# A change to a kernel

A Trainium2 kernel in Tile. Each change is traced through the code before it is run; then its result is given, and at the end why.

## The inputs

From the reference program:

~~~python
D_MODEL = 1024
BATCH = 1
SEQ = 512
DEPTH = 2
NUM_META = 16
MIX_WIDTH = D_MODEL
ATTN_HEADS = D_MODEL // 256
QK_NOPE_DIM = 128
QK_ROPE_DIM = 64
V_HEAD_DIM = 128
Q_LORA_RANK = 3 * D_MODEL // 8
KV_LORA_RANK = D_MODEL // 4
ATTN_WIDTH = ATTN_HEADS * V_HEAD_DIM
ATTN_SCALE = 1.0 / math.sqrt(QK_NOPE_DIM + QK_ROPE_DIM)
ROPE_THETA = 10000.0
Q_BLOCK = 128
SSM_WIDTH = MIX_WIDTH - ATTN_WIDTH
SSM_GROUP = 16
SSM_GROUPS = SSM_WIDTH // SSM_GROUP
SSM_STATE = 64
SSM_CHUNK = 128
DT_MIN = 0.001
DT_MAX = 0.1
IN_WIDTH = Q_LORA_RANK + KV_LORA_RANK + QK_ROPE_DIM + SSM_WIDTH
FFN_HIDDEN = -(-8 * D_MODEL // (3 * 256)) * 256
RMS_EPS = 1e-6
kernel_name = "hymba_mla_s5_hybrid_block"
~~~

The reference program's inputs, by name, type and shape:

~~~text
x: float32 [1, 512, 1024]
meta_tokens: float32 [16, 1024]
norm_mix_g: float32 [2, 1024]
w_in: float32 [2, 1024, 1216]
q_norm_g: float32 [2, 384]
w_uq: float32 [2, 384, 768]
kv_norm_g: float32 [2, 256]
w_ukv: float32 [2, 256, 1024]
ssm_a_re: float32 [2, 32, 64]
ssm_a_im: float32 [2, 32, 64]
ssm_log_dt: float32 [2, 32]
ssm_b_re: float32 [2, 32, 64, 16]
ssm_b_im: float32 [2, 32, 64, 16]
ssm_c_re: float32 [2, 32, 16, 64]
ssm_c_im: float32 [2, 32, 16, 64]
ssm_d: float32 [2, 512]
w_glu: float32 [2, 512, 512]
attn_out_g: float32 [2, 512]
ssm_out_g: float32 [2, 512]
w_o: float32 [2, 1024, 1024]
norm_ffn_g: float32 [2, 1024]
w_gate: float32 [2, 1024, 2816]
w_up: float32 [2, 1024, 2816]
w_down: float32 [2, 2816, 1024]
final_norm_g: float32 [1024]
~~~

## The kernel

This version passes the check below. Parts that the changes do not touch are left out, as marked.

~~~python
import math
from contextlib import ExitStack
import numpy as np
import concourse.bass as bass
import concourse.tile as tile
from concourse import mybir
from concourse._compat import with_exitstack
F32 = mybir.dt.float32
F32R = mybir.dt.float32r
BF16 = mybir.dt.bfloat16
I32 = mybir.dt.int32
AF = mybir.ActivationFunctionType
# ... lines 13 to 15 left out
SEQ = 512
DEPTH = 2
NM = 16
L = SEQ + NM
HALF = L // 2
NH = 4
# ... lines 22 to 37 stand in the diff
for _n, _k in (("mix", 8), ("q", 3), ("kv", 2), ("attn", 4), ("ssm", 4), ("ffn", 8), ("d", 4)):
    GAIN[_n] = (_c, _k)
    _c += _k
GAINS_L = _c
GAINS = GAINS_L * DEPTH + 8
@with_exitstack
def trunk(ctx: ExitStack, tc: tile.TileContext, A, out, dbg=None):
    nc = tc.nc
# ... lines 46 to 63 stand in the diff
        return ps.tile([128, 2, 512], F32, tag="acc", name=name)
    def halves(ap):
        return ap.rearrange("p (a b) -> p a b", a=2)
    def pv(p):
        return p[:, :, 0:HALF]
    def dump(name, ap):
        if name in dbg:
            nc.sync.dma_start(dbg[name], ap)
    def tt(e, o, a, b, op):
        e.tensor_tensor(out=o, in0=a, in1=b, op=op)
    def mul(e, o, a, b):
        tt(e, o, a, b, ALU.mult)
    h = []
    for k in range(8):
        t = cp.tile([128, L], F32, name=f"h{k}")
        nc.sync.dma_start(t, A["hT"][:, k, :])
        h.append(t)
    cst = cp.tile([128, 386], F32, name="cst")
    nc.scalar.dma_start(cst, A["cst"])
    gains = cp.tile([128, GAINS], F32, name="gains")
    nc.scalar.dma_start(gains, A["gains"])
    ident, ones = cst[:, 0:128], cst[:, 128:256]
    sneg, spos = cst[:, 384:385], cst[:, 385:386]
    rope = cp.tile([128, 2 * L], F32, name="rope")
# ... lines 88 to 93 left out
    def gain(l, n, k):
        c, _ = GAIN[n]
        c += l * GAINS_L + k
        return gains[:, c:c + 1]
    def wload(src, lo_on=V):
        n = src.shape[-1]
        raw = wp.tile([128, WC], F32, tag="raw", name="raw", bufs=3)
        nc.sync.dma_start(raw[:, :n], src)
        hi = wp.tile([128, WC], F32R, tag="whi", name="whi")
        lo = wp.tile([128, WC], F32R, tag="wlo", name="wlo")
        S.copy(hi[:, :n], raw[:, :n])
        tt(lo_on, lo[:, :n], raw[:, :n], hi[:, :n].bitcast(F32), ALU.subtract)
        return hi, lo
# ... lines 107 to 115 left out
    def linear(xs, src, evac, lo_on=V, ms=None):
        K = len(xs)
        per = src.shape[-1] // (K * 128)
        late = None
        for c in range(src.shape[0]) if ms is None else ms:
            w = wload(src[c], lo_on)
            for i in range(per):
                acc = acc2()
                product(acc, w, i * K * 128, xs)
                if late is not None:
                    evac(*late)
                late = c * per + i, acc
                yield
        evac(*late)
        yield
    def run(g):
        for _ in g:
            pass
    def split(dst, src, scale=None):
        hi, lo = dst
        if scale is None:
            S.copy(hi, src)
            tt(V, lo, src, hi.bitcast(F32), ALU.subtract)
        else:
# ... lines 140 to 154 stand in the diff
        V.tensor_scalar(out=y.bitcast(I32), in0=t.bitcast(I32), scalar1=-1, scalar2=0x5F3759DF, op0=ALU.mult, op1=ALU.add)
        for _ in range(3):
            mul(V, t, y, y)
# ... lines 158 to 165 stand in the diff
        S.activation(halves(row), acc[0:1, :, 0:HALF], AF.Copy, scale=1.0 / n, bias=eps)
        w = np_.tile([NC, 3 * CT], F32, tag="nw", name="nw", bufs=2)
        m, y, t = (w[:, i * CT:(i + 1) * CT] for i in range(3))
        nc.sync.dma_start(m, row)
        rsqrt(y, t, m)
# ... lines 171 to 177 stand in the diff
            nc.sync.dma_start(cols[:, 1:5], d[:, 16:L].rearrange("a (i p) -> p (a i)", p=128))
        return r
# ... lines 180 to 189 stand in the diff
        def rnd(o, x, c):
            E.tensor_scalar(out=o, in0=x, scalar1=c, scalar2=MAGIC, op0=ALU.mult, op1=ALU.add)
            E.tensor_scalar(out=o, in0=o, scalar1=-MAGIC, scalar2=None, op0=ALU.add)
        def stt(o, a, s, b, op0, op1):
            E.scalar_tensor_tensor(out=o, in0=a, scalar=s, in1=b, op0=op0, op1=op1)
        def exp(o, x):
            n, r, s = small("n"), small("r"), small("s")
            xc = small("xc")
            E.tensor_scalar(out=xc, in0=x, scalar1=-87.0, scalar2=88.0, op0=ALU.max, op1=ALU.min)
            rnd(n, xc, 1.4426950408889634)
            stt(r, n, -0.693359375, xc, ALU.mult, ALU.add)
            stt(r, n, 2.12194440e-4, r, ALU.mult, ALU.add)
# ... lines 202 to 208 stand in the diff
            stt(o, s, 1.0, e.bitcast(F32), ALU.add, ALU.mult)
        dt, mag, x, th = small("dt"), small("mag"), small("x"), small("th")
        exp(dt, ldt)
        yield
        mul(E, x, lr, dt)
        exp(mag, x)
        yield
        mul(E, th, li, dt)
        k, r, z, s, c = (small(n) for n in ("k", "r", "z", "s", "c"))
        rnd(k, th, 2.0 / math.pi)
# ... lines 219 to 230 left out
        yield
        m, am, b = small("m"), small("am"), small("b")
        rnd(m, k, 0.25)
        stt(m, m, -4.0, k, ALU.mult, ALU.add)
        stt(am, m, -1.0, m, ALU.mult, ALU.max)
        E.tensor_scalar(out=b, in0=am, scalar1=-1.0, scalar2=2.0, op0=ALU.mult, op1=ALU.add)
        mul(E, b, b, m)
        E.tensor_scalar(out=am, in0=am, scalar1=-1.0, scalar2=1.0, op0=ALU.mult, op1=ALU.add)
        cs, sn, t = small("cs"), small("sn"), small("t")
        mul(E, cs, am, c)
        mul(E, t, b, s)
        tt(E, cs, cs, t, ALU.subtract)
        mul(E, sn, am, s)
# ... lines 244 to 256 stand in the diff
            t1 = tq[:, 0:n]
            dr, di, ar, ai = re[:, d:d + n], im[:, d:d + n], re[:, a0:a0 + n], im[:, a0:a0 + n]
            mul(E, dr, ar, br)
            mul(E, t1, ai, bi)
            tt(E, dr, dr, t1, ALU.subtract)
            mul(E, di, ar, bi)
            mul(E, t1, ai, br)
            tt(E, di, di, t1, ALU.add)
        cmul(pr, pi, 2, 1, 1, pr[:, 1], pi[:, 1])
        cmul(pr, pi, 3, 2, 1, pr[:, 2], pi[:, 2])
        cmul(pr, pi, 5, 4, 1, pr[:, 4], pi[:, 4])
        yield
        nr, den, u = small("nr"), small("den"), small("u")
        CR, CI = small("CR"), small("CI")
        ni = pi[:, 1]
        E.tensor_scalar(out=nr, in0=pr[:, 1], scalar1=-1.0, scalar2=None, op0=ALU.add)
        mul(E, den, lr, lr)
        mul(E, u, li, li)
        tt(E, den, den, u, ALU.add)
        V.reciprocal(out=den, in_=den)
        mul(E, CR, nr, lr)
        mul(E, u, ni, li)
        tt(E, CR, CR, u, ALU.add)
        mul(E, CR, CR, den)
        mul(E, CI, ni, lr)
# ... lines 282 to 293 stand in the diff
            S.activation(pir[:, j], pi[:, 7 - j], AF.Copy, scale=sneg)
        S.activation(pr, pr, AF.Copy, scale=spos)
        S.activation(pi, pi, AF.Copy, scale=-1.0)
        yield
        mag8 = cp.tile([128, NL], F32, tag="mag8", name="mag8", bufs=DEPTH)
        mul(E, mag8, mag, mag)
        mul(E, mag8, mag8, mag8)
        mul(E, mag8, mag8, mag8)
        def square(dr, di, ar, ai):
            q = small("q")
            mul(E, q, ai, ai)
            mul(E, dr, ar, ar)
            tt(E, dr, dr, q, ALU.subtract)
            stt(di, ar, 2.0, ai, ALU.mult, ALU.mult)
        def power2(a, n):
            for i in range(n):
                b2 = small("e0"), small("e1")
# ... lines 311 to 318 stand in the diff
        E.tensor_scalar(out=a[1], in0=a[1], scalar1=sneg, scalar2=None, op0=ALU.mult)
        for x, n in ((lo, 3), (hi, 4)):
            E.memset(x[0][:, 0], 1.0)
# ... lines 322 to 330 left out
            yield
        prm["mag8", l] = mag8
        prm.update(prr=prr, pir=pir, CR=CRk, CIn=CIn, CIp=CIp, prs=pr, pim=pi, lo=lo, hi=hi)
    def prep_tables(l, q, ea, eb):
        gs = slice(q * 8, q * 8 + 8)
        def big(ap, ax, n):
            return ap[:, :, gs].rearrange("p t g -> p g t").unsqueeze(ax).to_broadcast([128, 8, 9, 8])
        hi = [big(x, 3, 9) for x in prm["hi"]]
        lo = [big(x, 2, 8) for x in prm["lo"]]
# ... lines 340 to 346 stand in the diff
            nc.sync.dma_start(dst[:, x * 8 * TW:(x + 1) * 8 * TW], t)
            yield
        mats["tab", l, q] = dst
# ... lines 350 to 356 stand in the diff
            return ap[:, gs].unsqueeze(2).to_broadcast([128, 4, HC])
        bb1, bb2, t = (raw[:, i * 64:(i + 1) * 64].rearrange("p (g h) -> p g h", g=4) for i in (4, 5, 6))
        for o, x, y, ci in ((bb1, b1, b2, "CIn"), (bb2, b2, b1, "CIp")):
            mul(ea, o, x, bh(prm["CR"]))
            mul(ea, t, y, bh(prm[ci]))
            tt(ea, o, o, t, ALU.add)
        yield
        def power(E, dst, tmp, x1, x2, p1, p2, n):
            def bt(ap):
                return ap.unsqueeze(2).to_broadcast([128, 4, n, HC])
            def bp(ap):
                return ap[:, :, gs].rearrange("p t g -> p g t").unsqueeze(3).to_broadcast([128, 4, n, HC])
            mul(E, dst, bt(x1), bp(p1))
# ... lines 370 to 387 stand in the diff
        mats["c8", l, u] = dst
# ... lines 389 to 395 stand in the diff
        mats["k", l, u] = dst
        yield
    def prep(l, ea, eb):
        yield from prep_small(l)
        for q in range(4):
            yield from prep_quarter(l, q, ea, eb)
    def prep_quarter(l, q, ea, eb):
        yield from prep_tables(l, q, ea, eb)
        for u in range(2):
            yield from prep_mats(l, q * 2 + u, ea, eb)
# ... lines 406 to 412 stand in the diff
                split((x[:, 0], x[:, 1]), h[k], gain(self.l, self.n, k))
                self.xs.append(x)
            self.sq.add(h[k])
        def R(self):
# ... lines 417 to 511 stand in the diff
                S.copy(sw[b * 32:(b + 1) * 32], src[(b ^ 1) * 32:((b ^ 1) + 1) * 32])
            mul(V, src, src, rcos)
            mul(V, sw, sw, rsin)
            tt(V, src, src, sw, ALU.add)
            split((dst[:, 0], dst[:, 1]), src)
        ud = [dp.tile([CT, 128, NC], F32, name=f"ud{l}_{q}") for q in range(4)]
# ... lines 518 to 529 stand in the diff
            tt(V, halves(t), pv(acc), halves(R()), ALU.mult)
            if m == 6:
                rope_to(kr, t)
                return
            if m < 6:
                i, xs2, sq, g = m - 4, ckv, sqkv, "kv"
            else:
# ... lines 537 to 588 stand in the diff
            Pw, off = wide("P"), 0
            for i in range(5):
                n, w = (16 if i == 0 else 128), ends[i]
                acc = acc2("sc")
                spans = [(0, 0, max(256, w))] if i < 4 else [(0, 0, HALF), (1, HALF, HALF)]
                qs = slice(tt0[i], tt0[i] + 128)
                for a, s0, sn in spans:
                    o, ks = acc[:, a, 0:sn], slice(s0, s0 + sn)
                    for j, (qi, ki) in enumerate(((0, 0), (0, 1), (1, 0))):
                        T.matmul(o, qn[hd][:, qi, qs], kn[hd][:, ki, ks], start=j == 0, stop=False)
                        T.matmul(o, qr[hd // 2][rows, qi, qs], kr[rows, ki, ks], start=False,
                                 stop=j == 2 and i == 4 and a == 0)
                dg = acc[:, 0, 0:16] if i == 0 else acc[:, 0, w - 128:w] if i < 4 else acc[:, 1, 136:264]
                mw = 16 if i == 0 else 128
                T.matmul(dg, identb, maskb[:, 0:mw], start=False, stop=True)
                sv = acc[0:n, 0, 0:w] if i < 4 else acc[0:n, :, 0:HALF]
                Pi = Pw[:, off:off + w]
                off += w
                po = Pi[0:n, 0:w] if i < 4 else halves(Pi)[0:n]
                st3 = np_.tile([128, 4], F32, tag="st", name="st")
                V.tensor_reduce(out=st3[0:n, 0:1], in_=sv, axis=AX.X if i < 4 else AX.XY, op=ALU.max)
                V.tensor_scalar(out=st3[0:n, 1:2], in0=st3[0:n, 0:1], scalar1=-SCALE, scalar2=None, op0=ALU.mult)
                S.activation(po, sv, AF.Exp, bias=st3[0:n, 1:2], scale=SCALE, accum_out=st3[0:n, 2:3])
                V.reciprocal(out=st3[0:n, 3:4], in_=st3[0:n, 2:3])
                V.tensor_scalar(out=Pi[0:n, 0:w], in0=Pi[0:n, 0:w], scalar1=st3[0:n, 3:4], scalar2=None, op0=ALU.mult)
                Ps.append(Pi)
                yield
        def values(hd, Ps):
            tiles = [pair("PT") for _ in range(4)]
            PT = [tiles[0], tiles[1], tiles[2], tiles[3], tiles[3]]
# ... lines 619 to 621 left out
            for j in range(5):
                sn, s0 = (16 if j == 0 else 128), tt0[j]
                pt = acc2("ptr")
                for i in range(j, 5):
                    n = 16 if i == 0 else 128
                    o = pt[0:sn, 1, 256:272] if i == 0 else pt[0:sn, (i - 1) // 2, ((i - 1) % 2) * 128:((i - 1) % 2) * 128 + 128]
                    T.transpose(o, Ps[i][0:n, s0:s0 + sn], ident[0:n, 0:n])
                x = PT[j]
                def part(c0, c1, src):
                    n = src.shape[0]
                    v = (lambda ap: ap) if len(src.shape) == 2 else halves
                    split((v(x[0:n, 0, c0:c1]), v(x[0:n, 1, c0:c1])), src)
                if j < 2:
                    part(0, 512, pt[0:sn, :, 0:256])
                    if j == 0:
                        part(512, 528, pt[0:sn, 1, 256:272])
# ... lines 638 to 644 left out
                yield
            acc = acc2("pvo")
            for a in range(2):
                js = range(3) if a == 0 else range(5)
                for j in js:
                    sn = 16 if j == 0 else 128
# ... lines 651 to 688 stand in the diff
            if not Ra:
                Ra.append(rnorm(sqa.acc, 512))
            t = single("wo")
            tt(V, halves(t), pv(acc), halves(Ra[0]), ALU.mult)
            tt(P, h[m], h[m], t, ALU.add)
        Rs = []
        def ev_ssm(m, acc):
            if not Rs:
                Rs.append(rnorm(sqs.acc, 512, 16 * EPS))
            t = single("wo")
            tt(V, halves(t), pv(acc), halves(Rs[0]), ALU.mult)
            hv = h[m].rearrange("p (c j) -> p j c", j=CT)
# ... lines 701 to 709 stand in the diff
        R2 = []
        def ev_up(i, ga, ua, hid):
            if not R2:
                R2.append(single("R2"))
                S.activation(R2[0], nf.R(), AF.Copy, scale=0.5)
            gt = wide("g")
            g, th = gt[:, 0:L], gt[:, L:2 * L]
            tt(V, halves(g), pv(ga), halves(nf.R()), ALU.mult)
            S.activation(th, g, AF.Tanh, scale=0.5)
            V.scalar_tensor_tensor(out=g, in0=th, scalar=1.0, in1=g, op0=ALU.add, op1=ALU.mult)
            tt(V, halves(th), pv(ua), halves(R2[0]), ALU.mult)
            mul(V, g, g, th)
# ... lines 722 to 727 stand in the diff
            last = t0 + ph == NHT
            for i in range(t0, t0 + ph):
# ... lines 730 to 735 stand in the diff
                ev_up(i, ga, ua, hid)
                step(nxt, 2)
            for m in range(8):
                w = wload(A["w_down"][l, m][:, t0 * 128:(t0 + ph) * 128])
                acc = acc2("da")
                product(acc, w, 0, hid)
                tt(V, halves(h[m]), pv(acc), halves(h[m]), ALU.add)
                if last:
# ... lines 744 to 749 stand in the diff
    for k in range(8):
        norms_in[0].add(k)
    for l in range(DEPTH):
        layer(l, norms_in[l], norms_in[l + 1], prep(l + 1, P, P) if l + 1 < DEPTH else iter(()))
    sq = norms_in[DEPTH].sq
    acc = acc2("nacc")
    for a in range(2):
        T.matmul(acc[:, a, 0:HALF], ones, sq.acc[:, a * HALF:(a + 1) * HALF], start=True, stop=True)
    m, y, t = single("fm"), single("fy"), single("ft")
    V.tensor_scalar(out=halves(m), in0=pv(acc), scalar1=1.0 / D, scalar2=EPS, op0=ALU.mult, op1=ALU.add)
    rsqrt(y, t, m)
    for k in range(8):
        o = single("o")
        V.scalar_tensor_tensor(out=o, in0=h[k], scalar=gains[:, GAINS_L * DEPTH + k:GAINS_L * DEPTH + k + 1], in1=y,
                               op0=ALU.mult, op1=ALU.mult)
        nc.sync.dma_start(out[:, k, :], o[:, NM:])
def _tiles(w, per):
    l, k, m = w.shape
    k, m = k // 128, m // 128
    w = w.reshape(l, k, 128, m // per, per, 128).transpose(0, 3, 2, 4, 1, 5)
    return np.ascontiguousarray(w).reshape(l, m // per, 128, per * k * 128)
def _constants():
    cst = np.zeros((128, 386), np.float32)
    cst[:, 0:128] = np.eye(128)
    cst[:, 128:256] = 1.0
    cst[:, 256:384] = np.where(np.arange(128)[None, :] <= np.arange(128)[:, None], 0.0, -1e30)
    cst[:, 384] = np.where(np.arange(128) < 64, -1.0, 1.0)
    cst[:, 385] = -cst[:, 384]
    inv = (1.0 / (np.float32(10000.0) ** (np.arange(0, 64, 2, dtype=np.float32) / np.float32(64)))).astype(np.float32)
    ang = np.arange(L, dtype=np.float32)[:, None] * inv[None, :]
    c, s = np.cos(ang).T, np.sin(ang).T
    rope = np.concatenate([np.concatenate([c, c, c, c]), np.concatenate([-s, s, -s, s])], axis=1).astype(np.float32)
    return cst, np.ascontiguousarray(rope)
def _layout(i):
    perm = np.arange(512).reshape(4, 8, 16).transpose(0, 2, 1).reshape(-1)
    a = {}
    h0 = np.concatenate([i["meta_tokens"], i["x"][0]], axis=0)
    a["hT"] = np.ascontiguousarray(h0.T.reshape(8, 128, L).transpose(1, 0, 2))
    w = i["w_in"]
    kr = w[:, :, 640:704]
# ... lines 790 to 801 stand in the diff
    a["w_gate"] = _tiles(i["w_gate"], 1)
    a["w_up"] = _tiles(i["w_up"], 1)
    a["w_down"] = _tiles(i["w_down"], 1)
    def col(v, k):
        return v.reshape(k, 128).T
    g = []
    for l in range(DEPTH):
        g += [col(i["norm_mix_g"][l], 8), col(i["q_norm_g"][l], 3), col(i["kv_norm_g"][l], 2), col(i["attn_out_g"][l], 4),
              col(i["ssm_out_g"][l][perm], 4), col(i["norm_ffn_g"][l], 8), col(i["ssm_d"][l][perm], 4)]
    g.append(col(i["final_norm_g"], 8))
    a["gains"] = np.concatenate(g, axis=1)
    re, im = (np.concatenate([x, x], axis=2).transpose(0, 2, 1) for x in (i["ssm_a_re"], i["ssm_a_im"]))
    dt = np.broadcast_to(i["ssm_log_dt"][:, None, :], (DEPTH, 128, G))
    a["ssmp"] = np.concatenate([re, im, dt], axis=2)
    def gph(x):
        return x.transpose(0, 2, 1, 3).reshape(DEPTH, 64, 8, 64).transpose(0, 2, 1, 3)
    br, bi = gph(i["ssm_b_re"]), gph(i["ssm_b_im"])
    cr, ci = gph(i["ssm_c_re"].transpose(0, 1, 3, 2)), gph(i["ssm_c_im"].transpose(0, 1, 3, 2))
    top = np.concatenate([br, bi, cr, ci], axis=3)
    bot = np.concatenate([bi, br, ci, cr], axis=3)
    a["ssmbc"] = np.concatenate([top, bot], axis=2)
    a["cst"], a["rope"] = _constants()
    return {k: np.ascontiguousarray(v) for k, v in a.items()}
def build(arrays, debug=()):
    import concourse.bacc as bacc
    nc = bacc.Bacc("TRN2", target_bir_lowering=False, num_devices=1)
    A = {k: nc.dram_tensor(k, v.shape, mybir.dt.from_np(v.dtype), kind="ExternalInput").ap() for k, v in arrays.items()}
# ... lines 829 to 840 left out
~~~

## The check

Each version is built for the chip and then run in the instruction-level simulator with its race detector on. The run must end, and the outputs must be finite and agree with the reference within bounds. A version can fail by a data race, a semaphore race, a deadlock, NaN or inf, wrong values, a read of memory that it has not written, or a refusal by the build. The simulator fills memory that was never written with NaN and refuses most reads of bytes that still belong to an earlier tile. Tile gives a tile its slot at its first write; tiles of one tag take their slots in the order in which the code first writes them, while other ready work may be reordered; a deadlock over slots is found when the kernel is built. The race detector takes semaphore waits and drains, with what follows from them, as order. Queue order serves between TensorE's matmuls and transposes, except in the row-tile case below; on another engine it does not order a compute instruction's write after an earlier compute instruction's read, whatever the distance. It also counts as data races, when nothing orders them, two engines on one PSUM bank and 32-partition quadrant, reads included; two matmuls from different row tiles of one tiling mode into one bank and quadrant; and two Pool instructions in which different Q7 cores both read or both write the same 16 partitions, the cores being counted from each operand's start partition. A wait on an engine's compute instruction covers its earlier compute instructions. Most reads of SBUF or PSUM bytes last written under another tensor's name are refused, padding included.

## Change 1, to the kernel above

~~~diff
--- before.py
+++ after.py
@@ -22,16 +22,18 @@
 G = 32
 HC = 16
 CT = 8
+PAIRS = 16
+SINGLES = 7
 NC = L // CT
 FFN = 2816
 NHT = FFN // 128
 EPS = 1e-6
 SCALE = 1.0 / math.sqrt(192.0)
 FFN_PHASES = (8, 7, 7)
-WEAVE = ((2, 2, 1), (1, 1, 1))
+WEAVE = ((7, 2, 1), (1, 1, 1))
 MAGIC = 12582912.0
 WC = 1024
-SW = 576
+SW = 528
 TW = 72
 GAIN = {}
 _c = 0
@@ -46,18 +48,25 @@
     dbg = dbg or {}
     def pool(name, bufs=1, **kw):
         return ctx.enter_context(tc.tile_pool(name=name, bufs=bufs, **kw))
-    cp, wp, pp, gp = pool("cp"), pool("wp", 2), pool("pp", 21), pool("gp", 4)
-    sp, qp, tp, np_ = pool("sp", 6), pool("qp", 11), pool("tp", 18), pool("np", 12)
+    cp, wp, pp = pool("cp"), pool("wp", 2), pool("pp", PAIRS)
+    sp, vp, np_ = pool("sp", SINGLES), pool("vp", 6), pool("np", 8)
     ps, ps1 = pool("ps", 3, space=bass.MemoryType.PSUM), pool("ps1", 2, space=bass.MemoryType.PSUM)
     dp = pool("dp", space=bass.MemoryType.DRAM)
     V, S, P, T = nc.vector, nc.scalar, nc.gpsimd, nc.tensor
     def pair(name):
         return pp.tile([128, 2, L], F32R, tag="pair", name=name)
-    def single(name, w=L, p=sp):
-        t = p.tile([128, SW], F32, tag="single", name=name)
-        return t[:, :w]
-    def side(name, w=L):
-        return single(name, w, qp)
+    def single(name):
+        return sp.tile([128, L], F32, tag="single", name=name)
+    scope = {}
+    def enter(n):
+        leave()
+        scope["cm"] = tc.tile_pool(name=f"{n}{len(mats)}", bufs=1)
+        scope["p"] = scope["cm"].__enter__()
+    def leave():
+        if "cm" in scope:
+            scope.pop("cm").__exit__(None, None, None)
+    def side(tag, w, bufs, name=None, dt=F32):
+        return scope["p"].tile([128, w], dt, tag=tag, name=name or tag, bufs=bufs)
     def wide(name):
         return sp.tile([128, 1360], F32, tag="wide", name=name, bufs=2)
     def acc2(name="acc"):
@@ -140,15 +149,14 @@
             S.activation(hi, src, AF.Copy, scale=scale)
             V.scalar_tensor_tensor(out=lo, in0=src, scalar=scale, in1=hi.bitcast(F32), op0=ALU.mult, op1=ALU.subtract)
     class Squares:
-        def __init__(self, name, get=single, on=V):
-            self.acc, self.name, self.get, self.on = None, name, get, on
-        def add(self, src):
+        def __init__(self, on=V):
+            self.acc, self.on = None, on
+        def add(self, src, spare=False):
+            t = src if spare else single("sq")
+            S.activation(t, src, AF.Square)
             if self.acc is None:
-                self.acc = self.get(self.name)
-                S.activation(self.acc, src, AF.Square)
+                self.acc = t
             else:
-                t = self.get(self.name + "t")
-                S.activation(t, src, AF.Square)
                 tt(self.on, self.acc, self.acc, t, ALU.add)
     def rsqrt(y, t, m):
         V.tensor_single_scalar(out=t.bitcast(I32), in_=m.bitcast(I32), scalar=1, op=ALU.logical_shift_right)
@@ -158,8 +166,8 @@
             V.scalar_tensor_tensor(out=t, in0=t, scalar=-0.5, in1=m, op0=ALU.mult, op1=ALU.mult)
             V.scalar_tensor_tensor(out=y, in0=t, scalar=1.5, in1=y, op0=ALU.add, op1=ALU.mult)
     norms = [0]
-    def rnorm(sq, n, eps=EPS, get=single, cols=None):
-        row = single("row")[0:1]
+    def rnorm(sq, n, eps=EPS, cols=None):
+        row = np_.tile([1, L], F32, tag="row", name="row", bufs=1)
         acc = acc2("nacc")
         for a in range(2):
             T.matmul(acc[0:1, a, 0:HALF], ones[:, 0:1], sq[:, a * HALF:(a + 1) * HALF], start=True, stop=True)
@@ -171,7 +179,7 @@
         d = dp.tile([1, L], F32, name=f"norm{norms[0]}")
         norms[0] += 1
         nc.sync.dma_start(d, y)
-        r = get("nr")
+        r = single("nr")
         nc.sync.dma_start(r, d.to_broadcast([128, L]))
         if cols is not None:
             nc.sync.dma_start(cols[0:16, 0:1], d[:, 0:16].rearrange("a p -> p a"))
@@ -180,10 +188,10 @@
     NL = G
     prm, mats = {}, {}
     def small(name):
-        return tp.tile([128, NL], F32, tag="small", name=name)
+        return side("small", NL, 24, name)
     def prep_small(l):
         E = V
-        raw = side("ssmp", 3 * NL)
+        raw = side("ssmp", 3 * NL, 1)
         nc.scalar.dma_start(raw, A["ssmp"][l])
         lr, li, ldt = small("lr"), raw[:, NL:2 * NL], raw[:, 2 * NL:3 * NL]
         E.tensor_scalar(out=lr, in0=raw[:, 0:NL], scalar1=-1e-4, scalar2=None, op0=ALU.min)
@@ -202,7 +210,7 @@
             E.tensor_scalar(out=s, in0=r, scalar1=1.0 / 5040, scalar2=None, op0=ALU.mult)
             for c in (1.0 / 720, 1.0 / 120, 1.0 / 24, 1.0 / 6, 0.5, 1.0):
                 stt(s, s, c, r, ALU.add, ALU.mult)
-            e = tp.tile([128, NL], I32, tag="int", name="e", bufs=2)
+            e = side("int", NL, 2, "e", I32)
             E.tensor_scalar(out=n, in0=n, scalar1=127.0, scalar2=None, op0=ALU.add)
             V.tensor_copy(e, n)
             V.tensor_single_scalar(out=e, in_=e, scalar=23, op=ALU.logical_shift_left)
@@ -244,13 +252,13 @@
         mul(E, t, b, c)
         tt(E, sn, sn, t, ALU.add)
         yield
-        pw = side("pw", 18 * NL)
+        pw = side("pw", 18 * NL, 1)
         pr, pi = (x.rearrange("p (t g) -> p t g", t=9) for x in (pw[:, 0:9 * NL], pw[:, 9 * NL:18 * NL]))
         E.memset(pr[:, 0], 1.0)
         E.memset(pi[:, 0], 0.0)
         mul(E, pr[:, 1], mag, cs)
         mul(E, pi[:, 1], mag, sn)
-        tq = tp.tile([128, 4 * NL], F32, tag="tq", name="tq", bufs=2)
+        tq = side("tq", 4 * NL, 2)
         tq = tq.rearrange("p (t g) -> p t g", t=4)
         def cmul(re, im, d, n, a0, br, bi):
             br, bi = (x.unsqueeze(1).to_broadcast([128, n, NL]) for x in (br, bi))
@@ -282,12 +290,12 @@
         mul(E, u, nr, li)
         tt(E, CI, CI, u, ALU.subtract)
         mul(E, CI, CI, den)
-        cc = tp.tile([128, 4 * NL], F32, tag="cc", name="cc", bufs=1)
+        cc = side("cc", 3 * NL, 1)
         CRk, CIn, CIp = (cc[:, i * NL:(i + 1) * NL] for i in range(3))
         V.tensor_copy(CRk, CR)
         E.tensor_scalar(out=CIn, in0=CI, scalar1=sneg, scalar2=None, op0=ALU.mult)
         E.tensor_scalar(out=CIp, in0=CI, scalar1=spos, scalar2=None, op0=ALU.mult)
-        pf = side("pf", 16 * NL)
+        pf = side("pf", 16 * NL, 1)
         prr, pir = (x.rearrange("p (t g) -> p t g", t=8) for x in (pf[:, 0:8 * NL], pf[:, 8 * NL:16 * NL]))
         for j in range(8):
             S.copy(prr[:, j], pr[:, 7 - j])
@@ -311,8 +319,8 @@
                 square(*b2, *a)
                 a = b2
             return a
-        lo_ = side("el", 16 * NL)
-        hi_ = side("eh", 18 * NL)
+        lo_ = side("el", 16 * NL, 1)
+        hi_ = side("eh", 18 * NL, 1)
         lo = [x.rearrange("p (t g) -> p t g", t=8) for x in (lo_[:, 0:8 * NL], lo_[:, 8 * NL:16 * NL])]
         hi = [x.rearrange("p (t g) -> p t g", t=9) for x in (hi_[:, 0:9 * NL], hi_[:, 9 * NL:18 * NL])]
         a = power2((cs, sn), 3)
@@ -340,7 +348,7 @@
         v = lambda ap: ap.rearrange("p (g a b) -> p g a b", g=8, b=8)
         dst = dp.tile([128, 2 * 8 * TW], F32, name=f"tab{l}_{q}")
         for x, E in ((0, ea), (1, eb)):
-            t, c = side("tab", 8 * TW), side("tabt", 8 * TW)
+            t, c = (side(f"tab{x}", 8 * TW, 2, n) for n in ("tab", "tabt"))
             mul(E, v(t), hi[0], lo[x])
             mul(E, v(c), hi[1], lo[1 - x])
             tt(E, t, t, c, ALU.add if x else ALU.subtract)
@@ -350,7 +358,7 @@
     def prep_mats(l, u, ea, eb):
         g0 = u * 4
         gs = slice(g0, g0 + 4)
-        raw = side("bc", 512)
+        raw = side("bc", 448, 2)
         nc.scalar.dma_start(raw[:, 0:256], A["ssmbc"][l, u])
         b1, b2, c1, c2 = (raw[:, i * 64:(i + 1) * 64].rearrange("p (g h) -> p g h", g=4) for i in range(4))
         def bh(ap):
@@ -370,18 +378,18 @@
             mul(E, tmp, bt(x2), bp(p2))
             tt(E, dst, dst, tmp, ALU.add)
         v4 = lambda ap: ap.rearrange("p (g t h) -> p g t h", g=4, h=HC)
-        X, tmp = side("X", 512), side("Xt", 512)
+        X, tmp = side("X", 512, 4), side("X", 512, 4, "Xt")
         power(ea, v4(X), v4(tmp), bb1, bb2, prm["prr"], prm["pir"], 8)
         pt = ps1.tile([128, 512], F32, tag="one", name="pt")
         for g in range(4):
             T.transpose(pt[:, g * 128:(g + 1) * 128], X[:, g * 128:(g + 1) * 128], ident)
-        XT = side("XT", 512)
+        XT = tmp
         S.copy(XT, pt)
         dst = dp.tile([128, 512], F32, name=f"xt{l}_{u}")
         nc.sync.dma_start(dst, XT)
         mats["xt", l, u] = dst
         yield
-        C, tmp = side("C", 576), side("Ct", 576)
+        C, tmp = side("C", 576, 3), side("C", 576, 3, "Ct")
         power(eb, v4(C), v4(tmp), c1, c2, prm["prs"], prm["pim"], 9)
         dst = dp.tile([128, 4, 128], F32, name=f"c8{l}_{u}")
         nc.sync.dma_start(dst, C.rearrange("p (g w) -> p g w", g=4)[:, :, 16:144])
@@ -389,7 +397,7 @@
         pk = ps1.tile([128, 512], F32, tag="one", name="pk")
         for g in range(4):
             T.matmul(pk[0:16, g * 128:(g + 1) * 128], bb1[:, g, :], C[:, g * 144:g * 144 + 128], start=True, stop=True)
-        K = side("K", 512)
+        K = tmp[:, 0:512]
         S.copy(K[0:16], pk[0:16])
         dst = dp.tile([16, 512], F32, name=f"k{l}_{u}")
         nc.sync.dma_start(dst, K[0:16])
@@ -406,7 +414,7 @@
     class Normed:
         def __init__(self, l, n):
             self.l, self.n, self.xs, self.r = l, n, [], None
-            self.sq = Squares("sq")
+            self.sq = Squares()
         def add(self, k):
             if self.n is not None:
                 x = pair("x")
@@ -417,95 +425,99 @@
             if self.r is None:
                 self.r = rnorm(self.sq.acc, D)
             return self.r
-    def ssm_states(l, q, ud):
-        U = side("U")
-        nc.sync.dma_start(U.rearrange("p (g c) -> p g c", c=NC), ud[q].rearrange("j (h g) c -> (j h) g c", h=HC))
-        ct, st = side("ct", 8 * TW), side("st", 8 * TW)
-        for x, t in enumerate((ct, st)):
-            nc.sync.dma_start(t, mats["tab", l, q][:, x * 8 * TW:(x + 1) * 8 * TW])
-        gc = lambda ap: ap.rearrange("p (g c) -> p g c", c=TW)[:, :, 0:NC]
-        g3 = lambda ap: ap.rearrange("p (g c) -> p g c", c=NC)
-        v, t = side("v"), side("vt")
-        for hf in range(2):
-            xt = side("xt", 512)
-            nc.sync.dma_start(xt, mats["xt", l, q * 2 + hf])
-            va = ps1.tile([128, 512], F32, tag="one", name="va")
-            for i in range(4):
-                g = hf * 4 + i
-                T.matmul(va[:, i * NC:(i + 1) * NC], xt[:, i * 128:(i + 1) * 128], U[:, g * NC:(g + 1) * NC], start=True, stop=True)
-            va, gs = g3(va[:, 0:HALF]), slice(hf * 4, hf * 4 + 4)
-            for b in (0, 64):
-                o = 64 - b
-                mul(V, g3(t)[o:o + 64, gs], va[b:b + 64], gc(st)[b:b + 64, gs])
-            mul(V, g3(v)[:, gs], va, gc(ct)[:, gs])
-        yield
-        tt(V, v, v, t, ALU.add)
-        z = t
-        for g in range(8):
-            m8 = prm["mag8", l][:, q * 8 + g:q * 8 + g + 1].to_broadcast([128, NC])
-            V.tensor_tensor_scan(g3(z)[:, g], m8, g3(v)[:, g], 0.0, ALU.mult, ALU.add)
-        yield
+    gc = lambda ap: ap.rearrange("p (g c) -> p g c", c=NC)
+    def ssm_states(l, u, ud):
+        q, hf = divmod(u, 2)
+        U = side("U", HALF, 4)
+        nc.sync.dma_start(gc(U), ud[q].rearrange("j (h g) c -> (j h) g c", h=HC)[:, hf * 4:hf * 4 + 4, :])
+        xt = side("xt", 512, 2)
+        nc.sync.dma_start(xt, mats["xt", l, u])
+        tab = side("cs", 8 * TW, 2)
+        nc.sync.dma_start(tab.rearrange("p (x w) -> p x w", x=2),
+                          mats["tab", l, q].rearrange("p (x w) -> p x w", x=2)[:, :, hf * 4 * TW:(hf + 1) * 4 * TW])
+        ct, st = (tab[:, x * 4 * TW:(x + 1) * 4 * TW].rearrange("p (g c) -> p g c", c=TW)[:, :, 0:NC] for x in range(2))
+        va = ps1.tile([128, 512], F32, tag="one", name="va")
+        for i in range(4):
+            T.matmul(va[:, i * NC:(i + 1) * NC], xt[:, i * 128:(i + 1) * 128], U[:, i * NC:(i + 1) * NC], start=True, stop=True)
+        va = gc(va[:, 0:HALF])
+        yield
+        v, t = side("v", HALF, 3), side("v", HALF, 3, "vt")
         for b in (0, 64):
             o = 64 - b
-            mul(V, g3(v)[o:o + 64], g3(z)[b:b + 64], gc(st)[b:b + 64])
-        mul(V, gc(ct), g3(z), gc(ct))
-        sv = t
-        s3 = g3(sv)
+            mul(V, gc(t)[o:o + 64], va[b:b + 64], st[b:b + 64])
+        mul(V, gc(v), va, ct)
+        tt(V, v, v, t, ALU.add)
+        sv = side("S", HALF, 4)
+        z, s3 = gc(t), gc(sv)
+        for i in range(4):
+            g = u * 4 + i
+            m8 = prm["mag8", l][:, g:g + 1].to_broadcast([128, NC])
+            V.tensor_tensor_scan(z[:, i], m8, gc(v)[:, i], 0.0, ALU.mult, ALU.add)
+        yield
+        for b in (0, 64):
+            o = 64 - b
+            mul(V, gc(v)[o:o + 64], z[b:b + 64], st[b:b + 64])
+        mul(V, ct, z, ct)
         P.memset(s3[:, :, 0:1], 0.0)
-        tt(V, s3[:, :, 1:NC], gc(ct)[:, :, 0:NC - 1], g3(v)[:, :, 0:NC - 1], ALU.subtract)
-        dump(f"S{l}_{q}", sv)
+        tt(V, s3[:, :, 1:NC], ct[:, :, 0:NC - 1], gc(v)[:, :, 0:NC - 1], ALU.subtract)
         yield
         return U, sv
-    def ssm_out(l, q, U, sv, ud, yd, G2):
-        ys = side("ys")
-        for hf in range(2):
-            mt = side("mt", 512)
-            mt3 = mt.rearrange("p (g w) -> p g w", g=4)
-            P.memset(mt, 0.0)
-            kd = mats["k", l, q * 2 + hf].rearrange("p (g w) -> p g w", g=4)
-            for i in range(8):
-                nc.sync.dma_start(mt3[i * 16:(i + 1) * 16, :, i * 16:128], kd[:, :, 0:128 - 16 * i])
-            c8 = side("c8", 512)
-            nc.sync.dma_start(c8, mats["c8", l, q * 2 + hf].rearrange("p g w -> p (g w)"))
-            ya = ps1.tile([128, 512], F32, tag="one", name="ya")
-            for i in range(4):
-                g = hf * 4 + i
-                o = ya[:, i * NC:(i + 1) * NC]
-                T.matmul(o, mt3[:, i, :], U[:, g * NC:(g + 1) * NC], start=True, stop=False)
-                T.matmul(o, c8[:, i * 128:(i + 1) * 128], sv[:, g * NC:(g + 1) * NC], start=False, stop=True)
-            S.copy(ys[:, hf * HALF:(hf + 1) * HALF], ya[:, 0:HALF])
-        nc.sync.dma_start(yd[q].rearrange("j (h g) c -> (j h) g c", h=HC), ys.rearrange("p (g c) -> p g c", c=NC))
-        yield
-        y, u = side("y"), side("u2")
+    def ssm_out(l, u, U, sv, yd):
+        q, hf = divmod(u, 2)
+        mt = side("mt", 512, 2)
+        mt3 = mt.rearrange("p (g w) -> p g w", g=4)
+        P.memset(mt, 0.0)
+        kd = mats["k", l, u].rearrange("p (g w) -> p g w", g=4)
+        for i in range(8):
+            nc.sync.dma_start(mt3[i * 16:(i + 1) * 16, :, i * 16:128], kd[:, :, 0:128 - 16 * i])
+        c8 = side("c8", 512, 2)
+        nc.sync.dma_start(c8, mats["c8", l, u].rearrange("p g w -> p (g w)"))
+        ya = ps1.tile([128, 512], F32, tag="one", name="ya")
+        for i in range(4):
+            c = slice(i * NC, (i + 1) * NC)
+            T.matmul(ya[:, c], mt3[:, i, :], U[:, c], start=True, stop=False)
+            T.matmul(ya[:, c], c8[:, i * 128:(i + 1) * 128], sv[:, c], start=False, stop=True)
+        ys = side("ys", HALF, 2)
+        S.copy(ys, ya[:, 0:HALF])
+        nc.sync.dma_start(yd[q].rearrange("j (h g) c -> (j h) g c", h=HC)[:, hf * 4:hf * 4 + 4, :], gc(ys))
+        yield
+    def ssm_gelu(l, q, ud, yd, G2):
+        y, t = side("y", L, 2), side("y", L, 2, "u2")
         nc.sync.dma_start(y.rearrange("p (j c) -> p j c", j=CT), yd[q].rearrange("j p c -> p j c"))
-        nc.sync.dma_start(u.rearrange("p (j c) -> p j c", j=CT), ud[q].rearrange("j p c -> p j c"))
-        V.scalar_tensor_tensor(out=y, in0=u, scalar=gain(l, "d", q), in1=y, op0=ALU.mult, op1=ALU.add)
-        t = u
+        nc.sync.dma_start(t.rearrange("p (j c) -> p j c", j=CT), ud[q].rearrange("j p c -> p j c"))
+        V.scalar_tensor_tensor(out=y, in0=t, scalar=gain(l, "d", q), in1=y, op0=ALU.mult, op1=ALU.add)
         S.activation(t, y, AF.Square)
         S.activation(t, t, AF.Copy, scale=0.044715, bias=1.0)
         mul(V, t, t, y)
         S.activation(t, t, AF.Tanh, scale=math.sqrt(2.0 / math.pi))
         V.scalar_tensor_tensor(out=t, in0=t, scalar=1.0, in1=y, op0=ALU.add, op1=ALU.mult)
-        x = gp.tile([128, 2, L], F32R, tag="g2", name="G2")
+        x = scope["p"].tile([128, 2, L], F32R, tag="g2", name="G2", bufs=4)
         split((x[:, 0], x[:, 1]), t)
         G2.append(x)
         dump(f"g{l}_{q}", t)
         yield
-    def ssm(l, ud, yd, G2, ready):
-        if l == 0:
-            yield from prep_small(0)
-        for q in range(4):
-            if l == 0:
-                yield from prep_quarter(l, q, V, P)
-            while q not in ready:
-                yield
-            U, sv = yield from ssm_states(l, q, ud)
-            yield from ssm_out(l, q, U, sv, ud, yd, G2)
+    def ssm(l, ud, yd, G2):
+        st = {}
+        def states(u):
+            st[u] = yield from ssm_states(l, u, ud)
+        for i in range(10):
+            gens = []
+            if i < 8:
+                gens.append(states(i))
+            if 1 <= i <= 8:
+                gens.append(ssm_out(l, i - 1, *st.pop(i - 1), yd))
+            if i >= 3 and i % 2 == 1:
+                gens.append(ssm_gelu(l, (i - 3) // 2, ud, yd, G2))
+            while gens:
+                for g in list(gens):
+                    if next(g, gens) is gens:
+                        gens.remove(g)
+                    yield
     def layer(l, nin, nout, nxt):
         R = nin.R
         cq, ckv = [None] * 3, [None] * 2
         kr = pair("kr")
-        sqq, sqkv = Squares("sqq", on=P), Squares("sqkv", on=P)
+        sqq, sqkv = Squares(P), Squares(P)
         def rope_to(dst, src):
             sw = single("sw")
             for b in range(4):
@@ -518,12 +530,11 @@
         yd = [dp.tile([CT, 128, NC], F32, name=f"yd{l}_{q}") for q in range(4)]
         def ev_in(m, acc):
             if m < 4:
-                u = side("u")
+                u = single("u")
                 perm = "p a (c j) -> p a c j"
                 tt(V, u.rearrange("p (j a c) -> p a c j", a=2, j=CT), pv(acc).rearrange(perm, j=CT),
                    halves(R()).rearrange(perm, j=CT), ALU.mult)
                 nc.sync.dma_start(ud[m].rearrange("j p c -> p j c"), u.rearrange("p (j c) -> p j c", j=CT))
-                ready.add(m)
                 dump(f"u{l}_{m}", u)
                 return
             t = single("z")
@@ -537,52 +548,61 @@
                 i, xs2, sq, g = m - 7, cq, sqq, "q"
             x = pair("c" + g)
             split((x[:, 0], x[:, 1]), t, gain(l, g, i))
-            sq.add(t)
+            sq.add(t, True)
             xs2[i] = x
-        G2 = []
-        ready = set()
-        sd = ssm(l, ud, yd, G2, ready)
-        ra, rb, rc = WEAVE[l]
         def step(g, n=1):
             for _ in range(n):
                 next(g, None)
-        for m in linear(nin.xs, A["w_in"][l], ev_in, P):
-            step(sd, ra)
+        ra, rb, rc = WEAVE[l]
+        first = prep(0, V, P) if l == 0 else iter(())
+        if l == 0:
+            enter("prep")
+        for m, _ in enumerate(linear(nin.xs, A["w_in"][l], ev_in, P)):
+            if m == 0:
+                nin.R()
+            step(first, ra)
+        run(first)
+        enter("side")
+        G2 = []
+        sd = ssm(l, ud, yd, G2)
         rv = np_.tile([128, 5], F32, tag="rv", name="rv", bufs=1)
         Rkv = rnorm(sqkv.acc, 256, cols=rv)
         Rq = rnorm(sqq.acc, 384)
         tt0 = [0, 16, 144, 272, 400]
         kn, qn, qr = [None] * 4, [None] * 4, [None] * 2
-        def scaled(dst, r):
-            def ev(m, acc):
-                t = single("z")
-                tt(V, halves(t), pv(acc), halves(r), ALU.mult)
-                x = pair("qk")
-                if m >= 4:
-                    rope_to(x, t)
-                    qr[m - 4] = x
-                else:
-                    split((x[:, 0], x[:, 1]), t)
-                    dst[m] = x
-            return ev
-        for _ in linear(ckv, A["w_uk"][l], scaled(kn, Rkv), P):
-            step(sd, rb)
-        vs = []
-        wv = wload(A["w_uv"][l], P)
-        for i in range(5):
-            n = 16 if i == 0 else 128
-            pvv = acc2("pvv")[:, 0]
-            for k in range(2):
-                for j, (xi, wt) in enumerate(((0, wv[0]), (0, wv[1]), (1, wv[0]))):
-                    T.matmul(pvv, ckv[k][:, xi, tt0[i]:tt0[i] + 128], wt[:, k * 512:(k + 1) * 512],
-                             start=k == 0 and j == 0, stop=k == 1 and j == 2)
-            x = pair("v")
-            split((x[0:n, 0, 0:512], x[0:n, 1, 0:512]), pvv[0:n], rv[0:n, i:i + 1])
-            vs.append(x)
-            step(sd, rb)
-        for _ in linear(cq, A["w_uq"][l], scaled(qn, Rq), P):
-            step(sd, rb)
-        am, sqa = [], Squares("sqa", on=P)
+        def ev_k(m, acc):
+            t = single("z")
+            tt(V, halves(t), pv(acc), halves(Rkv), ALU.mult)
+            kn[m] = pair("k")
+            split((kn[m][:, 0], kn[m][:, 1]), t)
+        def ev_q(m, acc):
+            t = single("z")
+            tt(V, halves(t), pv(acc), halves(Rq), ALU.mult)
+            x = pair("q")
+            if m % 3 == 2:
+                rope_to(x, t)
+                qr[m // 3] = x
+            else:
+                split((x[:, 0], x[:, 1]), t)
+                qn[m // 3 * 2 + m % 3] = x
+        vs = {}
+        def values_of(hp):
+            wv = wload(A["w_uv"][l, hp], P)
+            for i in range(5):
+                n = 16 if i == 0 else 128
+                pvv = acc2("pvv")[:, 0, 0:256]
+                for k in range(2):
+                    for j, (xi, wt) in enumerate(((0, wv[0]), (0, wv[1]), (1, wv[0]))):
+                        T.matmul(pvv, ckv[k][:, xi, tt0[i]:tt0[i] + 128], wt[:, k * 256:(k + 1) * 256],
+                                 start=k == 0 and j == 0, stop=k == 1 and j == 2)
+                x = vp.tile([128, 2, 256], F32R, tag="v", name="v")
+                split((x[0:n, 0], x[0:n, 1]), pvv[0:n], rv[0:n, i:i + 1])
+                vs[hp, i] = x
+                yield
+        def qkv(hp):
+            yield from linear(ckv, A["w_uk"][l], ev_k, P, (hp,))
+            yield from linear(cq, A["w_uq"][l], ev_q, P, range(hp * 3, hp * 3 + 3))
+        am, sqa = [], Squares(P)
         ends = [16, 144, 272, 400, 528]
         def scores(hd, Ps):
             rows = slice(64 * (hd % 2), 64 * (hd % 2) + 64)
@@ -651,38 +671,46 @@
                     w = 272 if j == 0 and a == 1 else 256
                     c = a * 256 - (256 if j == 3 else 0)
                     for z, (vi, pi) in enumerate(((0, 0), (0, 1), (1, 0))):
-                        T.matmul(acc[:, a, 0:w], vs[j][0:sn, vi, hd * 128:(hd + 1) * 128], PT[j][0:sn, pi, c:c + w],
+                        T.matmul(acc[:, a, 0:w], vs[hd // 2, j][0:sn, vi, hd % 2 * 128:hd % 2 * 128 + 128], PT[j][0:sn, pi, c:c + w],
                                  start=j == 0 and z == 0, stop=j == js[-1] and z == 2)
             ao = single("ao")
             S.copy(halves(ao[:, 16:528]), acc[:, :, 0:256])
             S.copy(ao[:, 0:16], acc[:, 1, 256:272])
             x = pair("am")
             split((x[:, 0], x[:, 1]), ao, gain(l, "attn", hd))
-            sqa.add(ao)
+            dump(f"ao{l}_{hd}", ao)
+            sqa.add(ao, True)
             am.append(x)
-            dump(f"ao{l}_{hd}", ao)
             yield
-        old = iter(())
-        for hd in range(NH):
-            Ps = []
-            new = scores(hd, Ps)
-            for _ in range(6):
-                step(new)
-                step(old)
+        def weave(*gens):
+            gens = list(gens)
+            while gens:
+                for g in list(gens):
+                    if next(g, gens) is gens:
+                        gens.remove(g)
                 step(sd, rc)
-            old = values(hd, Ps)
-        for _ in old:
-            step(sd, rc)
+        Ps = [[] for _ in range(NH)]
+        for _ in qkv(0):
+            step(sd, rb)
+        weave(scores(0, Ps[0]), values_of(0))
+        weave(scores(1, Ps[1]), qkv(1))
+        weave(values(0, Ps[0]))
+        weave(scores(2, Ps[2]))
+        weave(values(1, Ps[1]))
+        weave(scores(3, Ps[3]))
+        weave(values_of(1))
+        weave(values(2, Ps[2]))
+        weave(values(3, Ps[3]))
         run(sd)
-        sm, sqs = [], Squares("sqs", on=P)
+        sm, sqs = [], Squares(P)
         def ev_glu(m, acc):
             th, g2 = single("gl"), single("g2")
             S.activation(halves(th), pv(acc), AF.Tanh, scale=0.25)
             tt(P, g2, G2[m][:, 0].bitcast(F32), G2[m][:, 1].bitcast(F32), ALU.add)
             V.scalar_tensor_tensor(out=g2, in0=th, scalar=1.0, in1=g2, op0=ALU.add, op1=ALU.mult)
-            sqs.add(g2)
             x = pair("sm")
             split((x[:, 0], x[:, 1]), g2, gain(l, "ssm", m))
+            sqs.add(g2, True)
             sm.append(x)
         Ra = []
         def ev_attn(m, acc):
@@ -701,9 +729,9 @@
             tt(V, hv, hv, t.rearrange("p (j c) -> p j c", j=CT), ALU.add)
             nf.add(m)
         nf = Normed(l, "ffn")
-        run(linear(am, A["w_oa"][l], ev_attn, V, (0, 1)))
         run(linear(G2, A["w_glu"][l], ev_glu, P))
-        run(linear(am, A["w_oa"][l], ev_attn, V, (2, 3)))
+        leave()
+        run(linear(am, A["w_oa"][l], ev_attn, V))
         run(linear(sm, A["w_os"][l], ev_ssm, V))
         for k in range(8):
             dump(f"hm{l}_{k}", h[k])
@@ -722,6 +750,8 @@
             x = pair("hid")
             split((x[:, 0], x[:, 1]), g)
             hid.append(x)
+        if l + 1 < DEPTH:
+            enter("prep")
         t0 = 0
         for ph in FFN_PHASES:
             hid = []
@@ -730,6 +760,7 @@
                 wg = wload(A["w_gate"][l, i])
                 ga = acc2("ga")
                 product(ga, wg, 0, nf.xs)
+                nf.R()
                 wu = wload(A["w_up"][l, i])
                 ua = acc2("ua")
                 product(ua, wu, 0, nf.xs)
@@ -744,6 +775,7 @@
                     nout.add(m)
             t0 += ph
         run(nxt)
+        leave()
         for k in range(8):
             dump(f"hf{l}_{k}", h[k])
     norms_in = [Normed(0, "mix"), Normed(1, "mix"), Normed(None, None)]
@@ -790,12 +822,13 @@
     cols = np.concatenate([w[:, :, 704:][:, :, perm], w[:, :, 384:640], kr, kr, w[:, :, 0:384]], axis=2)
     a["w_in"] = _tiles(cols, 1)
     q = i["w_uq"].reshape(DEPTH, 384, 4, 192)
-    cols = np.concatenate([q[..., :128].reshape(DEPTH, 384, 512), q[..., 128:].reshape(DEPTH, 384, 256)], axis=2)
-    a["w_uq"] = _tiles(cols, 2)
+    cols = np.concatenate(
+        [q[:, :, g:g + 2, c:c + n].reshape(DEPTH, 384, 2 * n) for g in (0, 2) for c, n in ((0, 128), (128, 64))], axis=2)
+    a["w_uq"] = _tiles(cols, 1)
     kv = i["w_ukv"].reshape(DEPTH, 256, 4, 256)
-    a["w_uk"] = _tiles(np.ascontiguousarray(kv[..., :128]).reshape(DEPTH, 256, 512), 4)
-    v = np.ascontiguousarray(kv[..., 128:]).reshape(DEPTH, 2, 128, 512)
-    a["w_uv"] = np.ascontiguousarray(v.transpose(0, 2, 1, 3)).reshape(DEPTH, 128, 1024)
+    a["w_uk"] = _tiles(np.ascontiguousarray(kv[..., :128]).reshape(DEPTH, 256, 512), 2)
+    v = kv[..., 128:].reshape(DEPTH, 2, 128, 2, 256)
+    a["w_uv"] = v.transpose(0, 3, 2, 1, 4).reshape(DEPTH, 2, 128, 512)
     a["w_glu"] = _tiles(i["w_glu"][:, perm][:, :, perm], 2)
     a["w_oa"] = _tiles(i["w_o"][:, :512], 2)
     a["w_os"] = _tiles(i["w_o"][:, 512:][:, perm], 2)
~~~

### Trace

1. Hunks in order.
- Constants: `PAIRS = 16`, `SINGLES = 7`, `WEAVE[0]` from 2 to 7, SW 528.
- Pools: pp 21 to 16 slots, sp 6 to 7, new vp 6, np 12 to 8; gp, qp and tp go, and scoped pools come through `enter`/`leave`.
- Squares may square in place (`spare`); the row moves to np_ with bufs=1.
- Prep tiles get tags small/24, tab0, tab1, bc, X/4, C/3; XT and K alias tmp.
- ssm_states and ssm_out go per half quarter; ssm_gelu is split off; ssm becomes a ten-trip pipeline.
- layer: prep(0) woven into w_in, K/Q/V per head pair, new weave order, w_oa after w_glu, in-place squares.
- FFN: `enter("prep")`, early `nf.R()`.
- Host layouts of w_uq, w_uk, w_uv.

2. Does SBUF fit? Old total per partition: pp 21*4224 = 88704; gp 16896; sp 6*2304+10880 = 24704; qp 25344; tp 2304+256+1024+512 = 4096; np 384+192+32 = 608; wp 28672; cp call it c. That is 189024+c, and it fits. New fixed part: pp 67584; wp 28672; sp 14784+10880 = 25664; vp 6*2048 = 12288; np 256+192+32+2112 = 2592; sum 136800+c. Side scope: U 4224, xt 4096, cs 4608, v 3168, S 4224, mt 4096, c8 4096, ys 2112, y 4224, g2 16896 = 51744. Total 188544+c, 480 bytes below the old one with the same c. Prep scope: small 3072, ssmp 384, int 256, pw 2304, tq 1024, cc 384, pf 2048, el 2048, eh 2304, tabs 9216, bc 3584, X 8192, C 6912 = 41728, smaller. It fits.

3. Do scoped pools nest and outlive their readers? prep(0) is exhausted by `run(first)` before `enter("side")`. Its survivor mag8 comes from cp, and the tables go to DRAM. G2 sits in side; its last reader is ev_glu, emitted by `run(linear(G2, ...))`, final evac included, and then `leave()`. The second prep opens before the FFN and closes after `run(nxt)`. Only one scope is open at a time, opened last, so stack order holds. Names use len(mats): prep0, side28, prep28, side56.

4. Can 16 pair slots deadlock? w_in: 8 xs + kr + 2 ckv + 3 cq = 14. After it, 6; qkv(0) adds 2 k, 2 q and 1 rope = 11; qkv(1) adds 5 = 16, exactly full with nothing else taking a pair. Before values(0): cq (3) and the first five are released, 8 live, plus 4 PT and one am = 13. values(1): at most 14. Glu: 4 am + 4 sm. ev_ssm: 4 sm + 8. FFN phase 1: 8 xs + 8 hid = 16. Phase 2's first hid comes after the down product m=7 in code order. Last down loop: 7 hid + up to 8 nout = 15, since nf.xs has had its last reader. Code order is feasible throughout.

5. Singles, 7 slots. w_in peak: R, sqkv.acc, z, sw = 4. Attention: Rkv, Rq, z, sw = 4. Glu: sqa.acc, sqs.acc, gl, g2 = 4. ev_ssm: Rs, wo, nf acc, sq = 4. FFN: nr, R2, nout acc, sq = 4. The end: acc, fm, fy, ft, o = 5. All below 7.

6. Other tags. P tiles (wide, 2): scores 0 and 1 fill both; values(0) precedes scores(2), values(1) precedes scores(3). vp: values_of(0) takes 5; values_of(1) comes after values(1), the last reader of `vs[0, j]`. C has 3 slots with C and Ct live. v has 3 with two live. row/1: each rnorm's DMA reads row before the next writes it. PSUM: acc peak is ga, nacc, ua = 3, or acc, late, nacc = 3; 3*2+2 = 8 banks. ps1: va(i) stays over one yield while ya(i-1) is taken and read; two slots suffice.

7. Pipeline trips of ssm. i=0: states(0). i=1: states(1) with `st.pop(0)`, present because `while gens` drained. i=3: states(3), out(2), gelu(0); outs 0 and 1 ran at i=1,2. i=8: out(7). i=9: gelu(3), with outs 6 and 7 done. Every half is written before the gelu load.

8. Half-quarter shapes. The ud view `(j h) g c` merges because the j stride 128*66 equals 16 times the h stride 8*66. The slice 4 x 66 = 264 = HALF fills U. tab: 2 x 288 words from offset hf*288; ct and st read 66 of each 72, all written. Are the arithmetic hazards right? t receives swapped va*st, v = va*ct + t, the scan writes z = t, then v is overwritten with swapped z*st after the scan has read it. `s3` columns 1..65 come from `ct` minus v, column 0 from the memset. That is the old formula with a separate sv. Both SBUF inputs of `z[b:b + 64]`, `st[b:b + 64]` start at b, so the Trainium skill's warning on VectorE inputs in different quadrants is not met.

9. PSUM groups. In ya each column block runs start then stop before the next start. The skill's PSUM page says a start clears bits, not data, over the bank, so finished blocks stay. pvv's 256 columns run as one six-matmul group.

10. Are aliased tiles safe? XT = tmp: `power` has finished with tmp, 512 words fully written by `S.copy`. K = tmp[:, 0:512] is written and read on rows 0:16 only. bc is 448 = 7*64, indices up to 6. cc has 3 slices.

11. In-place squares: in ev_in, values and ev_glu the `split` readers of t precede `sq.add(..., True)`, and `dump` was moved ahead too. The write after reads is an ordinary tracked dependency.

12. Host layouts. w_uq columns per pair: nope 256, rope 128, so m=0,1,2 / 3,4,5; `m // 3 * 2 + m % 3` gives heads 0,1,2,3. w_uk: two chunks of per=2, m = 2hp+i. w_uv: (0,3,2,1,4) gives [hp][p][k][256], matching `wt[:, k * 256:...]` and `hd % 2 * 128`. w_oa: K=4, per=2, 1024 = WC.

13. Early norms: nin.R() at m=0 has every square added; nf.R() after the first gate product follows ev_ssm's eighth evac. The new rows are fully written before the DMA into m. rv serves rows 0:n only.

14. Left-out lines (88 to 93, 322 to 330, 619 to 621, 638 to 644) cannot be checked for the new names.

15. Weighing: no fault found. The riskiest new access is the first write in a side pool over bytes of the closed prep pool; every prep reader is emitted by `run(first)` before `enter("side")`, and the ordering of reuse is left to tile tracking. Next come the exactly full pair slots (16) and the space total, both closed by count. The forecast is a pass.

Verdict before the run: it passes the check (chance of passing: 82 in 100).

### Result

The version passed the check.

## Why change 1 passed

A near version deadlocked:

~~~text
DeadlockException: Deadlock detected!
Tile whi_2972 (needed by I-2974, InstTensorCopy from kernel.py::113) is waiting for a slot of tag 'whi' (without tag= or offset=, a tile's tag is its name) of pool 'wp' (bufs=2); all of that tag's slots are held by whi_2436, whi_2907.
Tile raw_3200 (needed by I-3201, InstDMACopy from kernel.py::110) is waiting for a slot of tag 'raw' (without tag= or offset=, a tile's tag is its name) of pool 'wp' (bufs=3); all of that tag's slots are held by raw_2970, raw_3057, raw_3138.
[cut]
~~~

From that version to this one:

~~~diff
--- before.py
+++ after.py
@@ -603,5 +603,4 @@
             yield from linear(ckv, A["w_uk"][l], ev_k, P, (hp,))
             yield from linear(cq, A["w_uq"][l], ev_q, P, range(hp * 3, hp * 3 + 3))
-            yield from values_of(hp)
         am, sqa = [], Squares(P)
         ends = [16, 144, 272, 400, 528]
@@ -690,13 +689,16 @@
                     if next(g, gens) is gens:
                         gens.remove(g)
-                    step(sd, rc)
+                step(sd, rc)
         Ps = [[] for _ in range(NH)]
         for _ in qkv(0):
             step(sd, rb)
-        weave(scores(0, Ps[0]))
-        more = qkv(1)
-        weave(scores(1, Ps[1]), more, values(0, Ps[0]))
-        weave(scores(2, Ps[2]), values(1, Ps[1]))
-        weave(scores(3, Ps[3]), values(2, Ps[2]))
+        weave(scores(0, Ps[0]), values_of(0))
+        weave(scores(1, Ps[1]), qkv(1))
+        weave(values(0, Ps[0]))
+        weave(scores(2, Ps[2]))
+        weave(values(1, Ps[1]))
+        weave(scores(3, Ps[3]))
+        weave(values_of(1))
+        weave(values(2, Ps[2]))
         weave(values(3, Ps[3]))
         run(sd)
~~~

The easiest place to break is the `v` tag of pool `vp`, which has 6 slots. `values_of(0)` fills 5, and heads 0 and 1 read them through `vs[hd // 2, j]`, so they are freed only after `values(1)`. In the passing version `weave(values_of(1))` comes after `weave(values(1))`, so every slot it needs can be freed.

In the near version `yield from values_of(hp)` ended `qkv(1)`, and `more` was woven with `scores(1)` and `values(0)`. Head pair 1 got the sixth slot for its first `v`. Its next three `pvv` tiles could then fill all 3 slots of `acc` while their `split` waited for `v`. `values(1)`, which alone frees those slots, comes later in code order and needs `acc` tiles itself.

The message shows `whi` held by whi_2436 and whi_2907, with `raw` full behind them. whi_2436 is likely the `wv` of `values_of(1)`, kept for its unfinished products; the cut message names neither `v` nor `acc`.

The deciding rule comes from the stated check: tiles of one tag are first written in code order, and a slot cycle is found at build. No program results, so no chip is reached. The pass says nothing about chip behaviour.

The trace in hindsight. The forecast was right. Step 6 decided it: `values_of(1)` comes after `values(1)`, the last reader of `vs[0, j]`. It did not follow the `acc` slots that would close the cycle if that order were reversed.

Step 4 is false in "qkv(1) adds 5 = 16, exactly full": `scores(0)` is already emitted and was the last reader of `kn[0]` and `qn[0]`, so 9 are live when `qkv(1)` starts and the sum is at most 14. Step 15 repeats it in "the exactly full pair slots (16)" as applied to attention; the FFN's 8 + 8 = 16 stands. The byte sums recount correctly. The pass settles the space and slot doubts for the build. Step 14 left the unprinted lines open.

To carry over. When generators are woven over shared pools, check that the last reader freeing a full tag is emitted before the next producer of that tag, and count the PSUM and weight tiles that the producer would hold while it waits.
